# A change to a kernel

A Trainium2 kernel in Tile. Each change is traced through the code before it is run; then its result is given, and at the end why.

## The inputs

From the reference program:

~~~python
D_MODEL = 2048
BATCH = 1
SEQ = 256
DEPTH = 1
DEC_BATCH = 8
DEC_SEQ = 8
PAST_LEN = 2048
PAGE_SIZE = 128
W_A = D_MODEL // 4
N_HEADS_A = 4
CONV_K = 31
W_B = D_MODEL // 4
N_HEADS_B = 4
HEAD_B = W_B // N_HEADS_B
CHUNK = 128
W_C = D_MODEL // 2
SSM_GROUP = 16
N_GROUPS_C = W_C // SSM_GROUP
SSM_STATE = 64
W_MIX = W_A + W_B + W_C
D_IN = 2 * W_A + 2 * W_B + W_C
D_FF = -(-(8 * D_MODEL) // (3 * 256)) * 256
EPS = 1e-6
LOG_DT_MIN = -6.907755
LOG_DT_MAX = -2.302585
kernel_name = "hymba_conv_gmlp_s5_decode_step"
_first_inputs = setup_inputs
_narrow_inputs = setup_inputs
~~~

The reference program's inputs, by name, type and shape:

~~~text
x_prompt: float32 [1, 256, 2048]
x_sample: float32 [8, 8, 2048]
state_conv: float32 [1, 8, 30, 512]
state_ssm_re: float32 [1, 8, 64, 64]
state_ssm_im: float32 [1, 8, 64, 64]
g_mix: float32 [1, 2048]
w_in: float32 [1, 2048, 3072]
conv_w: float32 [1, 31, 512]
conv_b: float32 [1, 512]
ln_a_g: float32 [1, 512]
ln_a_b: float32 [1, 512]
ln_v_g: float32 [1, 512]
ln_v_b: float32 [1, 512]
w_s: float32 [1, 4, 128, 128]
b_s: float32 [1, 4, 128]
a_re: float32 [1, 64, 64]
a_im: float32 [1, 64, 64]
log_dt: float32 [1, 64]
b_re: float32 [1, 64, 64, 16]
b_im: float32 [1, 64, 64, 16]
c_re: float32 [1, 64, 16, 64]
c_im: float32 [1, 64, 16, 64]
d_skip: float32 [1, 64, 16]
w_glu: float32 [1, 64, 16, 32]
b_glu: float32 [1, 64, 32]
w_out: float32 [1, 2048, 2048]
g_ffn: float32 [1, 2048]
w_gu: float32 [1, 2048, 11264]
w_down: float32 [1, 5632, 2048]
g_final: float32 [2048]
~~~

## The kernel

This version passes the check below. Parts that the changes do not touch are left out, as marked.

~~~python
import math
from contextlib import ExitStack
import concourse.bass as bass
import concourse.tile as tile
from concourse import mybir
from concourse.masks import make_identity
F32 = mybir.dt.float32
F32R = mybir.dt.float32r
I32 = mybir.dt.int32
AF = mybir.ActivationFunctionType
ALU = mybir.AluOpType
PSUM = bass.MemoryType.PSUM
NT = 320
NP = 256
KC = 16
EPS = 1e-6
MAGIC = 12582912.0
# ... lines 18 to 24 stand in the diff
def build(nc, tc, I, O):
    with ExitStack() as ctx:
        ctx.enter_context(tc.manual_schedule())
        _build(ctx, nc, tc, I, O)
class Vec:
    def __init__(self, v):
        self.v, self.t = v, 0.0
# ... lines 32 to 36 left out
    def tensor_tensor(self, out, a, b, op):
        self._add(out, 0.068, 0.00104)
        return self.v.tensor_tensor(out, a, b, op=op)
    def scalar_tensor_tensor(self, out, a, s, b, op0, op1):
        self._add(out, 0.129, 0.00104)
        return self.v.scalar_tensor_tensor(out, a, s, b, op0=op0, op1=op1)
    def tensor_scalar(self, out, a, s1, s2, op0, op1=None):
        self._add(out, 0.129, 0.0006)
        if op1 is None:
            return self.v.tensor_scalar(out, a, s1, s2, op0=op0)
        return self.v.tensor_scalar(out, a, s1, s2, op0=op0, op1=op1)
    def tensor_copy(self, out, a):
        self._add(out, 0.068, 0.00104)
        return self.v.tensor_copy(out, a)
# ... lines 51 to 59 left out
class Wait:
    def __init__(self, n):
        self.n = n
class Task:
    def __init__(self, prio, gen):
        self.prio, self.gen, self.due, self.done = prio, gen, 0, False
class Side:
    def __init__(self, vec):
        self.vec, self.live, self.now, self.pe = vec, [], 0, 0.0
    def add(self, prio, gen):
        t = Task(prio, gen)
        self.live.append(t)
        self.live.sort(key=lambda x: x.prio)
        return t
    def step(self, t):
        try:
            y = next(t.gen)
        except StopIteration:
            t.done = True
            self.live.remove(t)
            return None
        if isinstance(y, Wait):
            t.due = self.now + y.n
# ... lines 83 to 97 stand in the diff
            self.now += 1
            for t in list(self.live):
                if t.due <= self.now and not t.done:
                    self.step(t)
    def finish(self, t):
        self.until(lambda: t.done)
def _build(ctx, nc, tc, I, O):
    A, G, T = nc.scalar, nc.gpsimd, nc.tensor
    V = Vec(nc.vector)
    side = Side(V)
    wp = ctx.enter_context(tc.tile_pool(name="w", bufs=3))
    ap4 = ctx.enter_context(tc.tile_pool(name="a4", bufs=12))
    kp = ctx.enter_context(tc.tile_pool(name="k", bufs=1))
    dp = ctx.enter_context(tc.tile_pool(name="d", bufs=2, space=bass.MemoryType.DRAM))
    pacc = ctx.enter_context(tc.tile_pool(name="pacc", bufs=3, space=PSUM))
    psm = ctx.enter_context(tc.tile_pool(name="psm", bufs=2, space=PSUM))
    psc = ctx.enter_context(tc.tile_pool(name="psc", bufs=3, space=PSUM))
    mixers = ExitStack()
    mp = mixers.enter_context(tc.tile_pool(name="mix", bufs=1))
    def acc():
        return pacc.tile([128, 512], F32, tag="acc", name="acc")
    def sm():
        return psm.tile([128, 512], F32, tag="sm", name="sm")
    def sc():
        return psc.tile([128, 512], F32, tag="sc", name="sc")
    def a4(dt, name):
        return ap4.tile([128, 4, NT], dt, tag="a4", name=name)
# ... lines 125 to 130 stand in the diff
        if u < len(units):
            d = units[u]
            d["raw"] = wp.tile([128, d["n"]], F32, tag="raw", name="raw")
            nc.sync.dma_start(d["raw"], d["src"])
    def split_hi(u):
        if u < len(units):
            d = units[u]
            d["hi"] = wp.tile([128, d["n"]], F32R, tag="hi", name="hi")
            A.activation(d["hi"], d["raw"], AF.Copy)
    def split_lo(u):
# ... lines 141 to 154 stand in the diff
            def pre():
# ... lines 156 to 162 stand in the diff
                    k = u + j
                    mm3(box.ps[:, :NT], hi[:, j * 128:(j + 1) * 128], lo[:, j * 128:(j + 1) * 128], r[k][0], r[k][1],
                        k == 0, k == n - 1)
            return pre, mm
        out = []
        for u in range(0, n, 8):
            m = min(8, n - u)
            pre, mm = make(u, m)
            out.append((src[:, u * 128:(u + m) * 128], m * 128, mm, m * 0.408, pre,
                        (lambda: post(box.ps[:, :NT])) if u + m == n else None))
        return out
# ... lines 174 to 179 stand in the diff
    def x_load(q, j, n):
        nc.sync.dma_start(xs[q][:, j:j + n, :], I["xT"][:, 4 * q + j:4 * q + j + n, :])
    prm = tmp("t2", (128, 256))[:, 0:96].rearrange("p (a b) -> p a b", a=3)
    nc.gpsimd.dma_start(prm, I["s5p"])
    cv = tmp("cv", (128, 4, 3))
    nc.gpsimd.dma_start(cv, I["cv"])
    bgl = tmp("bgl", (128, 8, 2))
    nc.gpsimd.dma_start(bgl, I["bgl"])
    cw = tmp("cw", (128, 4, 31))
    nc.gpsimd.dma_start(cw, I["cw"])
    dsk = tmp("dsk", (128, 8))
    nc.gpsimd.dma_start(dsk, I["dsk"])
    bld = tmp("lnv", (128, 2, 32, 16))
    nc.gpsimd.dma_start(bld, I["s5b"])
# ... lines 194 to 201 stand in the diff
    make_identity(nc, ident)
    bds, zpads = [], []
    for i in range(2):
        b_ = tmp(f"zpad{i}", (128, 30 + NT))
        G.memset(b_[:, 0:30], 0.0)
        zpads.append(b_)
    for i in range(2):
        b_ = tmp(f"bd{i}", (128, 2, 4, 5, 2, 16))
        G.memset(b_, 0.0)
        bds.append(b_)
    bbd = tmp("bbd", (128, 2, 4, 2, 16))
    G.memset(bbd, 0.0)
    kpad = tmp("kpad", (128, 7 * 32))
    G.memset(kpad[:, 0:96], 0.0)
    cent = kp.tile([128, 128], F32, name="cent")
    id32 = kp.tile([128, 32], F32, name="id32")
# ... lines 218 to 220 left out
        A.activation(r0, var, AF.Abs_reciprocal_sqrt, bias=epst[:, 0:1], scale=1.0 / n)
        t = pool.tile(shape, F32, tag=big + "1", name=big + "1")
        A.activation(t, r0, AF.Square, scale=SQH / math.sqrt(n))
# ... lines 224 to 229 left out
        V.scalar_tensor_tensor(r, t, 1.5, r0, op0=SUB, op1=MULT)
        yield None
        return r
    E = G
# ... lines 234 to 245 left out
        E.tensor_scalar(out, x, MAGIC, None, op0=ADD)
        E.tensor_scalar(out, out, MAGIC, None, op0=SUB)
# ... lines 248 to 253 left out
        E.tensor_scalar(t, a, s, None, op0=op0)
        E.tensor_tensor(out, t, b, op=op1)
# ... lines 256 to 258 left out
        E.tensor_scalar(n, xc, 1.4426950408889634, None, op0=MULT)
# ... lines 260 to 263 left out
        E.tensor_scalar(p, r, cs[0], None, op0=MULT)
        for c in cs[1:]:
            stt(p, p, c, r, ADD, MULT)
        E.tensor_scalar(n, n, 127.0, 8388608.0, op0=ADD, op1=MULT)
# ... lines 268 to 272 left out
    ld, ar, ai = prm[:, 0, :], prm[:, 1, :], prm[:, 2, :]
    dt = exp_(ld)
    da, th = pt(), pt()
    E.tensor_tensor(da, dt, ar, op=MULT)
    E.tensor_tensor(th, dt, ai, op=MULT)
# ... lines 278 to 284 left out
    rr, r2, sp = pt((128, 2, 32)), pt((128, 2, 32)), pt((128, 2, 32))
# ... lines 286 to 292 left out
    E.tensor_tensor(r2, rr, rr, op=MULT)
    cs = [(-1) ** (k // 2) / math.factorial(k) for k in range(15, 1, -2)]
    E.tensor_scalar(sp, r2, cs[0], None, op0=MULT)
# ... lines 296 to 299 left out
    E.tensor_scalar(hf, k5, 0.5, None, op0=MULT)
    round_(fr, hf)
    E.tensor_tensor(fr, hf, fr, op=SUB)
    E.tensor_tensor(fr, fr, fr, op=MULT)
    E.tensor_scalar(fr[:, 0, :], fr[:, 0, :], -8.0, 1.0, op0=MULT, op1=ADD)
    E.tensor_scalar(fr[:, 1, :], fr[:, 1, :], 8.0, 1.0, op0=MULT, op1=SUB)
    E.tensor_tensor(sp, sp, fr, op=MULT)
# ... lines 307 to 312 left out
    def cmul(o, x, y):
        E.tensor_tensor(u1, pw[:, 0, x, :], pw[:, 0, y, :], op=MULT)
        E.tensor_tensor(u2, pw[:, 1, x, :], pw[:, 1, y, :], op=MULT)
        E.tensor_tensor(pw[:, 0, o, :], u1, u2, op=SUB)
# ... lines 317 to 319 left out
    cmul(2, 1, 1)
    cmul(3, 2, 1)
    cmul(4, 2, 2)
    a4r = tmp("a4r", (128, 2, 32))
    a4i = tmp("a4i", (128, 2, 32))
    for i in range(2):
        E.tensor_copy(a4r[:, i, :], pw[:, 0, 4, :])
# ... lines 327 to 337 stand in the diff
        V.reciprocal(rd, den)
        V.tensor_tensor(d2, den, rd, op=MULT)
        V.tensor_scalar(d2, d2, -1.0, 2.0, op0=MULT, op1=ADD)
        V.tensor_tensor(rd, rd, d2, op=MULT)
    def k_params():
        abi = pw[:, 1, 1, :]
        E.tensor_scalar(pr, pw[:, 0, 1, :], 1.0, None, op0=SUB)
        E.tensor_tensor(u1, pr, ar, op=MULT)
        E.tensor_tensor(u2, abi, ai, op=MULT)
        E.tensor_tensor(u1, u1, u2, op=ADD)
        E.tensor_tensor(kk[:, 0, :], u1, rd, op=MULT)
        E.tensor_tensor(u1, abi, ar, op=MULT)
        E.tensor_tensor(u2, pr, ai, op=MULT)
        E.tensor_tensor(u1, u1, u2, op=SUB)
        E.tensor_tensor(kk[:, 1, :], u1, rd, op=MULT)
    def bc(x, n=16):
        return x.unsqueeze(len(x.shape)).to_broadcast(list(x.shape) + [n])
    xh, xl = [a4(F32R, "xh") for _ in range(4)], [a4(F32R, "xl") for _ in range(4)]
    hrows = [(xh[k // 4][:, k % 4, :], xl[k // 4][:, k % 4, :]) for k in range(KC)]
    def x_split(q, a=0, b=4):
        for j in range(a, b):
# ... lines 359 to 376 stand in the diff
        S["rstd"] = yield from inv_sqrt(mp, pv[:, :NT], [128, NT], "rs", False, 16.0)
        pc = sm()
        for b_, o in enumerate((0, 128, 192)):
            T.matmul(pc[:, b_:b_ + 1], ssq[:, o:o + 128], ones128[:, 0:1], start=True, stop=True)
        yield Wait(2)
        S["rcol"] = yield from inv_sqrt(mp, pc[:, 0:3], [128, 3], "rc", False, 16.0)
    stage = [None] * 8
    S["of"] = 0
    def out_tile():
        while S["of"] == 6:
            yield Wait(1)
        S["of"] += 1
        return tmp("of", bufs=6)
    def post_gate(h):
        def f(ps):
            side.until(lambda: "rstd" in S)
            gs = S["gs", h] = tmp("gs", bufs=2)
            V.tensor_tensor(gs, ps, S["rstd"], op=MULT)
            A.activation(gs, gs, AF.Tanh, scale=0.5)
        return f
    def post_val(h):
        def f(ps):
            side.until(lambda: h < 2 or ("zp", h - 2) in S)
            vs = tmp("vs")
            V.scalar_tensor_tensor(vs, ps, 0.5, S["rstd"], op0=MULT, op1=MULT)
            V.scalar_tensor_tensor(zpads[h % 2][:, 30:30 + NT], S["gs", h], 1.0, vs, op0=ADD, op1=MULT)
            side.add(5 + h, mix_a(h))
        return f
    def mix_a(h):
# ... lines 406 to 417 left out
        for k in range(31):
            src = zp[:, :, k:k + 8, :].rearrange("p i r s -> p i (r s)")
# ... lines 420 to 428 left out
        V.tensor_tensor(f[0], f[0], f[1], op=ADD)
# ... lines 430 to 437 left out
    def mix_a_tail(h, yc):
        sq = tmp("sqa")
# ... lines 440 to 442 left out
        T.matmul(var[:, :NT], ones128, sq, start=True, stop=True)
        side.pe += 0.53
        yield Wait(2)
        r = yield from inv_sqrt(mp, var[:, :NT], [128, NT], None, True)
        V.tensor_tensor(r, yc[:, :NT], r, op=MULT)
        t = tmp("sqa")
        A.activation(t, r, AF.Tanh, scale=nhg[:, h, :], bias=hb[:, h, :])
        A.activation(r, r, AF.Identity, scale=nhg[:, h, :], bias=hb[:, h, :])
        yield Wait(2)
        V.scalar_tensor_tensor(t, t, 1.0, r, op0=ADD, op1=MULT)
        o = yield from out_tile()
        A.activation(o[:, 0:NP].rearrange("p (s i r) -> p i r s", s=8, i=4),
                     t[:, 0:NP].rearrange("p (i r s) -> p i r s", i=4, r=8), AF.Copy)
        A.activation(o[:, NP:].rearrange("p (s t) -> p t s", s=8), t[:, NP:].rearrange("p (t s) -> p t s", t=8), AF.Copy)
# ... lines 457 to 464 stand in the diff
            if ct == 0:
                S["U"] = tmp("U", (128, 8, 4, 80))
            us, U = tmp("zc", (128, 4, 80), bufs=2), S["U"]
            V.tensor_tensor(us, ps.rearrange("p (q j) -> p j q", j=4),
                            S["rstd"].rearrange("p (q j) -> p j q", j=4), op=MULT)
# ... lines 470 to 482 stand in the diff
        w1, w2 = w12[:, 0], w12[:, 1]
        kr, ki = bc(kk[:, 0, :]), bc(kk[:, 1, :])
        for o, x, y, op in ((0, 0, 1, SUB), (1, 1, 0, ADD)):
            V.tensor_tensor(w1, kr, bld[:, x], op=MULT)
            yield None
            V.tensor_tensor(w2, ki, bld[:, y], op=MULT)
            yield "gap"
            V.tensor_tensor(bb[:, o], w1, w2, op=op)
# ... lines 491 to 519 stand in the diff
        for k in (ct, ct + 1):
            if k < 8 and ("craw", k) not in S:
                S["craw", k] = tmp("craw", (128, 2, 4, 16), bufs=2)
                nc.gpsimd.dma_start(S["craw", k], I["s5c"][:, :, 4 * k:4 * k + 4, :])
        return S["craw", ct]
    def c_glu_w(ct):
# ... lines 526 to 565 stand in the diff
                    yield Wait(1)
                U = S["U"]
                for ri in range(2):
                    pe = sc()
                    for p in range(4):
                        T.matmul(pe[:, 80 * p:80 * p + 80], ps[ri][:, p, :], U[:, ct, p, :], start=True, stop=True)
# ... lines 572 to 636 stand in the diff
            for p in range(4):
                o = py[:, 80 * p:80 * p + 80]
                T.matmul(o, cat(bd[:, 0, p, 1:5]), H[:, 0, 4 * i + p, 0:80], start=True, stop=False)
                T.matmul(o, cat(bd[:, 1, p, 1:5]), H[:, 1, 4 * i + p, 0:80], start=False, stop=False)
                T.matmul(o, Tt[:, p, :], U[:, i, p, :], start=False, stop=True)
            side.pe += 1.65
# ... lines 643 to 655 stand in the diff
        for ct in range(8):
            while side.now < S.get(("z due", ct), 1e9):
                yield Wait(1)
            zf = S["zc", ct].rearrange("p a b -> p (a b)")
            wg = c_glu_w(ct)
            pa, pg = sc(), sc()
            T.matmul(pa[:, :NT], wg[:, 0], zf, start=True, stop=True)
            T.matmul(pg[:, :NT], wg[:, 1], zf, start=True, stop=True)
            del S["zc", ct]
            S["glu"] = ct + 1
            side.pe += 1.07
            t1, t2 = tmp("g1"), tmp("g2")
            A.activation(t1, pa[:, :NT], AF.Identity, scale=0.5, bias=hbgl[:, ct, 0:1])
            A.activation(t2, pg[:, :NT], AF.Tanh, scale=0.5, bias=hbgl[:, ct, 1:2])
            yield Wait(3)
# ... lines 671 to 677 stand in the diff
            yield Wait(2)
            V.tensor_tensor(l, o, h.bitcast(F32), op=SUB)
# ... lines 680 to 687 stand in the diff
        nc.gpsimd.dma_start(wst, I["wst"])
        for h in range(4):
            G.affine_select(wst[:, h, 0:128], wst[:, h, 0:128], pattern=[[1, 128]], base=0, channel_multiplier=-1,
                            compare_op=ALU.is_ge, fill=0.0)
            G.affine_select(wst[:, h, 128:192], wst[:, h, 128:192], pattern=[[1, 64]], base=64, channel_multiplier=-1,
                            compare_op=ALU.is_ge, fill=0.0)
    def v_pre(u):
        def f():
            if u == 0:
                S["pv"] = [acc() for _ in range(3)]
        return f
    def v_mm(u):
        def f(hi, lo, a, b):
            for j in range(a // 4, b // 4):
                k = 2 * u + j
                rh, rl = hrows[k]
                c = slice(512 * j, 512 * j + 512)
                for p, o in zip(S["pv"], (0, 128, 192)):
                    T.matmul(p, rh[:, o:o + 128], hi[:, c], start=k == 0, stop=False)
                    T.matmul(p, rl[:, o:o + 128], hi[:, c], start=False, stop=False)
# ... lines 708 to 714 stand in the diff
        S["b"] = side.add(2, b_task())
    def b_task():
        yield Wait(2)
        while "lnv" not in S:
            yield Wait(1)
        vt = S["vt"]
# ... lines 721 to 727 left out
        rv = yield from inv_sqrt(mp, mv[:, :, 1], [128, 3], "rv", False)
        for b in range(3):
            V.tensor_scalar(vt[:, b], vt[:, b], mv[:, b, 0:1], rv[:, b:b + 1], op0=SUB, op1=MULT)
            yield None
        for i, op in enumerate((MULT, ADD)):
            for b in range(3):
                V.tensor_tensor(vt[:, b], vt[:, b], S["lnv"][:, i], op=op)
                yield None
        nc.gpsimd.dma_start(O["ncv"], vt[64:128, 2])
# ... lines 737 to 743 stand in the diff
            T.matmul(px[:, 128:256], vt[:, 1, c], wst[:, h, 0:128], start=True, stop=True)
# ... lines 745 to 763 stand in the diff
        if "xa" not in X:
            side.until(lambda: "crows" in S)
            X["xa"] = [a4(F32, "xa") for _ in range(4)]
            X["row"] = [X["xa"][k // 4][:, k % 4, :] for k in range(KC)]
            side.add(4, split_ab())
    def split_ab():
        rows = X["ab"] = [None] * 8
        t = [(a4(F32R, "oh"), a4(F32R, "ol")) for _ in range(2)]
        todo = list(range(8))
        while todo:
            ready = [j for j in todo if stage[j] is not None]
            if not ready:
                yield Wait(1)
# ... lines 777 to 790 left out
    Q = {}
    def need_ab():
        if "hh" not in Q:
            side.until(lambda: not side.live)
            mixers.close()
            fp = Q["fp"] = ctx.enter_context(tc.tile_pool(name="ffn", bufs=1))
            Q["hh"] = [fp.tile([128, 4, NT], F32R, tag=f"hh{i}", name=f"hh{i}") for i in range(4)]
            Q["hl"] = [fp.tile([128, 4, NT], F32R, tag=f"hl{i}", name=f"hl{i}") for i in range(4)]
            Q["rows"] = [(Q["hh"][k // 4][:, k % 4, :], Q["hl"][k // 4][:, k % 4, :]) for k in range(KC)]
            Q["ss"] = [fp.tile([128, NT], F32, name="ss2"), fp.tile([128, NT], F32, name="ss3")]
    def add_sq(s, x, m):
        q = Q["fp"].tile([128, NT], F32, tag="sq", name="sq", bufs=2)
        A.activation(q, x, AF.Square)
        if m == 0:
            V.tensor_copy(s, q)
        else:
# ... lines 807 to 812 stand in the diff
            V.tensor_tensor(x, ps, x, op=ADD)
            V.tensor_tensor(x, x, xr, op=ADD)
            g = gcols[:, 1, m:m + 1]
            h, l = Q["rows"][m]
            A.activation(h, x, AF.Copy, scale=g)
            V.scalar_tensor_tensor(l, x, g, h.bitcast(F32), op0=MULT, op1=SUB)
            add_sq(Q["ss"][0], x, m)
            if m == 15:
                Q["pv"] = sm()
                T.matmul(Q["pv"][:, :NT], ones128, Q["ss"][0], start=True, stop=True)
        return f
    def rstd2():
        if "rstd" not in Q:
# ... lines 826 to 833 left out
    def post_g(f):
        def fn(ps):
            gs = Q["g", f] = Q["fp"].tile([128, NT], F32, tag="fg", name="fg", bufs=2)
# ... lines 837 to 839 left out
    def post_up(f):
        def fn(ps):
# ... lines 842 to 848 left out
            ub = fp.tile([128, NT], F32, tag="fu", name="fu", bufs=2)
            V.tensor_tensor(ub, ps, Q["rstd"], op=MULT)
            V.tensor_tensor(ub, ub, Q["g", f], op=MULT)
            h, l = Q["cur"][0][:, f % 4, :], Q["cur"][1][:, f % 4, :]
            A.activation(h, ub, AF.Copy)
            V.tensor_tensor(l, ub, h.bitcast(F32), op=SUB)
            frows[f] = (h, l)
        return fn
    def post_d(b, m):
        def fn(ps):
            x = X["row"][m]
            V.tensor_tensor(x, ps, x, op=ADD)
            if b == 2:
                add_sq(Q["ss"][1], x, m)
        return fn
    g0, v0 = a_units(0)
# ... lines 865 to 873 stand in the diff
    for u in range(8):
        unit(I["wv"][u], 1024, v_mm(u), 3.84, v_pre(u), v_post if u == 7 else None)
    for h in range(4):
        add_tile(I["win"][16 + h], lambda: hrows, post_u(h))
    for m in range(16):
        add_tile(I["wout"][m][:, 1024:2048], lambda: S["crows"], post_oc(m), need=need_c)
    for m in range(16):
        add_tile(I["wout"][m][:, 0:1024], lambda: X["ab"], post_oab(m), need=need_ab)
    def gate_up(b):
        for f in range(*FF_BLOCKS[b]):
            add_tile(I["wgu"][f], lambda: Q["rows"], post_g(f))
            add_tile(I["wgu"][44 + f], lambda: Q["rows"], post_up(f))
    def down(b):
        f0, f1 = FF_BLOCKS[b]
        for m in range(16):
            add_tile(I["wdn"][m][:, f0 * 128:f1 * 128], lambda: [frows[f] for f in range(f0, f1)], post_d(b, m))
    gate_up(0)
    gate_up(1)
    down(0)
    gate_up(2)
    down(1)
    down(2)
# ... lines 896 to 906 stand in the diff
    x_split(0, 2, 4)
    x_split(1)
    split_hi(1)
# ... lines 910 to 926 stand in the diff
                A.activation(id32[s, :], ident[s, s], AF.Copy)
            A.activation(hbgl, bgl, AF.Copy, scale=0.5)
# ... lines 929 to 940 stand in the diff
            d["pre"]()
        n = d["n"] // 128
        for i in range(4):
            d["mm"](d["hi"], d["lo"], n * i // 4, n * i // 4 + n // 4)
            side.pe += d["cost"] / 4
            side.run()
        for k in ("raw", "hi", "lo", "mm", "pre", "post"):
# ... lines 948 to 951 left out
    T.matmul(Q["pv"][:, :NT], ones128, Q["ss"][1], start=True, stop=True)
    del Q["rstd"]
# ... lines 954 to 957 left out
_OUT = {
    "yT": (128, 16, 320), "ncp": (4, 128, 30), "ncs": (4, 128, 240), "nss": (128, 2, 32, 9), "ncv": (64, 512),
}
def layout(i):
# ... lines 962 to 982 left out
    bs = f["b_s"][0]
    a["bs"] = np.concatenate([bs, np.tile(bs[:, :8], (1, 8))], 1)
    ws = f["w_s"][0]
    wst = np.zeros((128, 4, 192), np.float32)
# ... lines 987 to 1000 left out
    wg = f["w_glu"][0].reshape(8, 8, 16, 2, 16)
# ... lines 1002 to 1016 left out
def kernel(**inputs):
# ... lines 1018 to 1021 left out
    I = {k: nc.dram_tensor(f"in_{k}", v.shape, F32, kind="ExternalInput").ap() for k, v in arrays.items()}
    O = {k: nc.dram_tensor(f"out_{k}", s, F32, kind="ExternalOutput").ap() for k, s in _OUT.items()}
# ... lines 1024 to 1027 left out
~~~

## The check

Each version is built for the chip and then run in the instruction-level simulator with its race detector on. The run must end, and the outputs must be finite and agree with the reference within bounds. A version can fail by a data race, a semaphore race, a deadlock, NaN or inf, wrong values, a read of memory that it has not written, or a refusal by the build. The simulator fills memory that was never written with NaN and refuses most reads of bytes that still belong to an earlier tile. Tile gives a tile its slot at its first write; tiles of one tag take their slots in the order in which the code first writes them, while other ready work may be reordered; a deadlock over slots is found when the kernel is built. The race detector takes semaphore waits and drains, with what follows from them, as order. Queue order serves between TensorE's matmuls and transposes, except in the row-tile case below; on another engine it does not order a compute instruction's write after an earlier compute instruction's read, whatever the distance. It also counts as data races, when nothing orders them, two engines on one PSUM bank and 32-partition quadrant, reads included; two matmuls from different row tiles of one tiling mode into one bank and quadrant; and two Pool instructions in which different Q7 cores both read or both write the same 16 partitions, the cores being counted from each operand's start partition. A wait on an engine's compute instruction covers its earlier compute instructions. Most reads of SBUF or PSUM bytes last written under another tensor's name are refused, padding included.

## Change 1, to the kernel above

~~~diff
--- before.py
+++ after.py
@@ -18,7 +18,7 @@
 MULT, ADD, SUB = ALU.mult, ALU.add, ALU.subtract
 FF_BLOCKS = [(0, 16), (16, 32), (32, 44)]
 SQH = math.sqrt(0.5)
-LAT = 7
+GAP = 3
 def window(ap, off, dims):
     base = ap[:, 0:1]
     return bass.AP(tensor=base.tensor, offset=base.offset + off, ap=[list(base.ap[0])] + [list(d) for d in dims])
@@ -83,15 +83,21 @@
         return y
     def run(self):
         self.now += 1
+        for t in list(self.live):
+            if t.prio < 1 and t.due <= self.now and not t.done:
+                self.step(t)
         skip = None
-        while True:
-            ready = [t for t in self.live if t.due <= self.now]
-            if not ready or self.vec.t > self.pe:
+        while self.vec.t <= self.pe:
+            ready = [t for t in self.live if t.due <= self.now and t.prio >= 1]
+            if not ready:
                 break
             t = ready[0]
-            if t is skip and len(ready) > 1:
-                t = ready[1]
-            skip = ready[0] if self.step(t) == "gap" and t is ready[0] else None
+            if t is skip:
+                if len(ready) > 1 and ready[1].prio < GAP:
+                    t = ready[1]
+                else:
+                    self.vec.t += 0.13
+            skip = t if self.step(t) == "gap" else None
         self.vec.t = max(self.vec.t, self.pe - 1.0)
     def until(self, cond):
         while not cond():
@@ -125,6 +131,7 @@
     def tmp(tag, shape=(128, NT), dt=F32, bufs=1):
         return mp.tile(list(shape), dt, tag=tag, name=tag, bufs=bufs)
     units = []
+    S = {}
     def unit(src, n, mm, cost, pre=None, post=None):
         units.append(dict(src=src, n=n, mm=mm, cost=cost, pre=pre, post=post))
     def load(u):
@@ -141,14 +148,17 @@
         if u < len(units):
             d = units[u]
             d["lo"] = wp.tile([128, d["n"]], F32R, tag="lo", name="lo", bufs=2)
-            V.tensor_tensor(d["lo"], d["raw"], d["hi"].bitcast(F32), op=SUB)
+            n = d["n"] // 2 if "share" in S else d["n"]
+            if n < d["n"]:
+                G.tensor_tensor(d["lo"][:, n:], d["raw"][:, n:], d["hi"][:, n:].bitcast(F32), op=SUB)
+            V.tensor_tensor(d["lo"][:, :n], d["raw"][:, :n], d["hi"][:, :n].bitcast(F32), op=SUB)
     def mm3(ps, wh, wl, rh, rl, start, stop):
         T.matmul(ps, wh, rh, start=start, stop=False)
         T.matmul(ps, wh, rl, start=False, stop=False)
         T.matmul(ps, wl, rh, start=False, stop=stop)
     class Box:
         ps = None
-    def tile_units(src, rows, post, need=None):
+    def tile_units(src, rows, post, need=None, psum=acc):
         n = src.shape[1] // 128
         box = Box()
         def make(u, m):
@@ -156,7 +166,7 @@
                 if need is not None:
                     need()
                 if u == 0:
-                    box.ps = acc()
+                    box.ps = psum()
             def mm(hi, lo, a, b):
                 r = rows()
                 for j in range(a, b):
@@ -174,6 +184,10 @@
     def add_tile(*a, **k):
         for x in tile_units(*a, **k):
             unit(*x)
+    epst = kp.tile([128, 1], F32, name="epst")
+    nc.vector.memset(epst, EPS)
+    warm = kp.tile([128, 1], F32, name="warm")
+    A.activation(warm, epst, AF.Copy)
     gcols = kp.tile([128, 3, KC], F32, name="gcols")
     nc.sync.dma_start(gcols, I["gcols"])
     xs = [a4(F32, "x") for _ in range(4)]
@@ -194,8 +208,6 @@
     hbgl = tmp("hbgl", (128, 8, 2))
     nhg = tmp("nhg", (128, 4, 1))
     hb = tmp("hb", (128, 4, 1))
-    epst = kp.tile([128, 1], F32, name="epst")
-    G.memset(epst, EPS)
     ones128 = kp.tile([128, 128], F32, name="ones128")
     G.memset(ones128, 1.0 / 128)
     ident = kp.tile([128, 128], F32, name="ident")
@@ -327,11 +339,9 @@
     E.tensor_scalar(a4i[:, 0, :], pw[:, 1, 4, :], -1.0, None, op0=MULT)
     E.tensor_copy(a4i[:, 1, :], pw[:, 1, 4, :])
     pr, kk = pt(), tmp("kk", (128, 2, 32))
-    rdd = tmp("r2", (128, 2, 32))
-    rd = rdd[:, 0]
+    rd = tmp("r10", (128, 2, 16)).rearrange("p a b -> p (a b)")
     def rd_params():
-        dd = tmp("r1", (128, 2, 32))
-        den, d2 = dd[:, 0], dd[:, 1]
+        den, d2 = (tmp(t, (128, 2, 16)).rearrange("p a b -> p (a b)") for t in ("r20", "r21"))
         V.tensor_tensor(den, ar, ar, op=MULT)
         V.tensor_tensor(d2, ai, ai, op=MULT)
         V.tensor_tensor(den, den, d2, op=ADD)
@@ -359,18 +369,26 @@
             g = gcols[:, 0, 4 * q + j:4 * q + j + 1]
             A.activation(xh[q][:, j, :], xs[q][:, j, :], AF.Copy, scale=g)
             V.scalar_tensor_tensor(xl[q][:, j, :], xs[q][:, j, :], g, xh[q][:, j, :].bitcast(F32), op0=MULT, op1=SUB)
-    S = {}
     def norm_task():
-        b = tmp("H", (128, 2, 4, NT))
-        s = b[:, 0]
+        b, c = tmp("H", (128, 2, 4, NT)), tmp("U", (128, 2, 4, NT))
+        sq = [b[:, 0], b[:, 1], c[:, 0], c[:, 1]]
+        s = sq[0]
         for i in range(4):
-            A.activation(b[:, min(i, 1)], xs[i], AF.Square)
-            yield Wait(2)
-            if i:
-                V.tensor_tensor(s, s, b[:, 1], op=ADD)
+            A.activation(sq[i], xs[i], AF.Square)
+            yield Wait(1)
+        V.tensor_tensor(s, s, sq[1], op=ADD)
+        yield Wait(1)
+        V.tensor_tensor(sq[2], sq[2], sq[3], op=ADD)
+        yield Wait(1)
+        V.tensor_tensor(s, s, sq[2], op=ADD)
         V.tensor_tensor(s[:, 0:2, :], s[:, 0:2, :], s[:, 2:4, :], op=ADD)
         V.tensor_tensor(s[:, 0, :], s[:, 0, :], s[:, 1, :], op=ADD)
+        xs.clear()
+        S["m"] = [a4(F32, "m") for _ in range(4)]
+        for t in S["m"][:3]:
+            G.memset(t, 0.0)
         ssq = s[:, 0, :]
+        yield Wait(4)
         pv = sm()
         T.matmul(pv[:, :NT], ones128, ssq, start=True, stop=True)
         yield None
@@ -457,8 +475,9 @@
         S["tail", h] = True
         stage[h] = o
     def a_units(h):
-        return (tile_units(I["win"][8 + 2 * h], lambda: hrows, post_gate(h)),
-                tile_units(I["win"][9 + 2 * h], lambda: hrows, post_val(h)))
+        ps = acc if h else sc
+        return (tile_units(I["win"][8 + 2 * h], lambda: hrows, post_gate(h), psum=ps),
+                tile_units(I["win"][9 + 2 * h], lambda: hrows, post_val(h), psum=ps))
     def post_cu(ct):
         def f(ps):
             side.until(lambda: "rstd" in S)
@@ -470,13 +489,18 @@
             if ct % 2 == 0:
                 S["du"] = dp.tile([128, 2, 4, 80], F32, tag="du", name="du")
             du = S["du"]
-            nc.sync.dma_start(du[:, ct % 2], us)
-            if ct % 2 == 1:
-                for j in range(4):
-                    nc.sync.dma_start(U[32 * j:32 * j + 32, ct - 1:ct + 1],
-                                      du[:, :, j, :].rearrange("(p g) t q -> g t p q", p=4))
-                S["U due", ct // 2] = side.now + LAT
+            side.add(0.1, u_layout(ct, us, du))
         return f
+    def u_layout(ct, us, du):
+        U = S["U"]
+        yield Wait(2)
+        nc.sync.dma_start(du[:, ct % 2], us)
+        if ct % 2 == 1:
+            yield Wait(4)
+            for j in range(4):
+                nc.sync.dma_start(U[32 * j:32 * j + 32, ct - 1:ct + 1],
+                                  du[:, :, j, :].rearrange("(p g) t q -> g t p q", p=4))
+            S["U due", ct // 2] = side.now + 4
     def bb_task():
         bb = S["bb"] = tmp("bb", (128, 2, 32, 16))
         w12 = tmp("wv", (128, 2, 32, 16))
@@ -491,29 +515,32 @@
             yield None
         h0 = S["h0"] = tmp("wv", (128, 1536))[:, 0:512].rearrange("p (a b c) -> p a b c", a=2, b=32)
         nc.gpsimd.dma_start(h0, I["h0"])
-        side.add(1, c_states())
-    def powers(ct, src, p0, step):
+        side.add(0.6, c_states())
+        side.add(0.7, c_mats())
+    def powers(E, bd, ct, src, p0, step, tags):
         n, s0 = (3, 0) if step < 0 else (4, 1)
         sl = slice(p0, None if p0 + n * step < 0 else p0 + n * step, step)
         q = slice(4 * ct, 4 * ct + 4)
-        bd = bds[ct % 2]
         def pb(ri):
             return bc(pw[:, ri, sl, q].rearrange("p s q -> p q s"))
         def xb(ri):
             return src[:, ri].unsqueeze(2).to_broadcast([128, 4, n, 16])
         for o, x, y, op in ((0, 0, 1, SUB), (1, 1, 0, ADD)):
-            v1, v2 = tmp("t1", (128, 4, n, 16)), tmp("t2", (128, 4, n, 16))
-            G.tensor_tensor(v1, pb(0), xb(x), op=MULT)
-            G.tensor_tensor(v2, pb(1), xb(y), op=MULT)
+            v1, v2 = (tmp(t, (128, 320 if t[0] == "g" else 256))[:, 0:64 * n].rearrange("p (a b c) -> p a b c", a=4, b=n) for t in tags)
+            E.tensor_tensor(v1, pb(0), xb(x), op=MULT)
+            yield None
+            E.tensor_tensor(v2, pb(1), xb(y), op=MULT)
+            yield "gap"
             if step > 0:
                 op = ADD if op == SUB else SUB
             for g in range(2):
                 s = slice(64 * g, 64 * g + 64)
-                G.tensor_tensor(bd[s, o, :, s0:s0 + n, g, :], v1[s], v2[s], op=op)
+                E.tensor_tensor(bd[s, o, :, s0:s0 + n, g, :], v1[s], v2[s], op=op)
+            yield None
+    def power0(bd, src, slot):
         for g in range(2):
             s = slice(64 * g, 64 * g + 64)
-            A.activation(bd[s, :, :, 0 if step > 0 else 3, g, :], src[s], AF.Copy)
-        return bd
+            A.activation(bd[s, :, :, slot, g, :], src[s], AF.Copy)
     def cat(x):
         return x.rearrange("p j g c -> p (j g c)")
     def c_raw(ct):
@@ -526,40 +553,29 @@
         for k in (ct, ct + 1):
             if k < 8 and ("wg", k) not in S:
                 S["wg", k] = tmp("wg", (128, 2, 128), bufs=2)
-                nc.gpsimd.dma_start(S["wg", k], I["wglu"][k])
+                nc.sync.dma_start(S["wg", k], I["wglu"][k])
         return S["wg", ct]
-    def c_matrices(ct, bb):
-        for g in range(2):
-            s = slice(64 * g, 64 * g + 64)
-            A.activation(bbd[s, :, :, g, :], bb[s, :, 4 * ct:4 * ct + 4, :], AF.Copy)
-        r = c_raw(ct)
-        G.tensor_scalar(r[:, 1], r[:, 1], -1.0, None, op0=MULT)
-        bd = powers(ct, r, 1, 1)
-        yield Wait(9)
-        pr_ = sc()
-        for p in range(4):
-            for ri in range(2):
-                T.matmul(pr_[32 * p:32 * p + 32, 0:128], bbd[:, ri, p].rearrange("p g c -> p (g c)"),
-                         cat(bd[:, ri, p, 0:4]), start=ri == 0, stop=ri == 1, tile_position=(0, 32 * p))
-        side.pe += 0.6
-        A.activation(kpad[:, 128:224], pr_[:, 32:128], AF.Copy)
-        yield Wait(2)
-        V.scalar_tensor_tensor(kpad[:, 96:128], id32, dsk[:, ct:ct + 1], pr_[:, 0:32], op0=MULT, op1=ADD)
-        Tt = tmp("P", (128, 4, 128), bufs=2)
-        dk = dp.tile([128, 224], F32, tag="dk", name="dk")
-        nc.sync.dma_start(dk, kpad)
-        for j in range(4):
-            nc.sync.dma_start(Tt[32 * j:32 * j + 32],
-                              dk[:, (3 - j) * 32:(3 - j) * 32 + 128].rearrange("(p g) x -> g p x", p=4))
-        return bd, Tt
+    def c_inputs():
+        src = S["src"] = [S["bb"][:, :, 4 * ct:4 * ct + 4, :] for ct in range(8)]
+        for ct in range(8):
+            while ct - S["T"] >= 2:
+                yield Wait(1)
+            for _ in powers(G, bds[ct % 2], ct, src[ct], 3, -1, ("t1", "t2")):
+                yield Wait(1)
+            S["b due", ct] = side.now + 2
+        S["P"] = True
     def c_states():
-        bb = S["bb"]
         H = S["H"] = tmp("H", (128, 2, 32, 81))
-        F = tmp("F", (128, 2, 32, 9))
+        S["F"] = tmp("F", (128, 2, 32, 9))
+        S["scratch"] = tmp("lnv", (128, 2, 2, 32, 8))
         G.memset(H[:, :, :, 0], 0.0)
-        bd = [powers(ct, bb[:, :, 4 * ct:4 * ct + 4, :], 3, -1) for ct in range(2)]
-        yield Wait(6)
+        side.add(0.59, c_inputs())
         for i in range(9):
+            while i < 8 and side.now < S.get(("b due", i), 1e9):
+                yield Wait(1)
+            if i < 8:
+                power0(bds[i % 2], S["src"][i], 3)
+                yield Wait(1)
             ct = i - 1
             if ct >= 0:
                 while side.now < S.get(("U due", ct // 2), 1e9):
@@ -572,65 +588,120 @@
                     A.activation(H[:, ri, 4 * ct:4 * ct + 4, 1:81], pe[:, :NT].rearrange("p (a q) -> p a q", a=4),
                                  AF.Copy)
                 side.pe += 1.1
+                if ct == 3:
+                    side.add(1, recurrence(0))
+                    side.add(0.4, c_out())
             if i < 8:
                 ps = []
                 for ri in range(2):
                     pt_ = sc()
                     for p in range(4):
-                        T.transpose(pt_[:, 128 * p:128 * p + 128], cat(bd[i % 2][:, ri, p, 0:4]), ident)
+                        T.transpose(pt_[:, 128 * p:128 * p + 128], cat(bds[i % 2][:, ri, p, 0:4]), ident)
                     P = tmp("P", (128, 4, 128), bufs=2)
                     A.activation(P, pt_.rearrange("p (a b) -> p a b", a=4), AF.Copy)
                     ps.append(P)
                 side.pe += 0.45
-                if i < 6:
-                    bd[i % 2] = powers(i + 2, bb[:, :, 4 * i + 8:4 * i + 12, :], 3, -1)
-                yield Wait(5)
-        side.add(1.5, c_mats())
+                S["T"] = i + 1
+                yield Wait(2)
+        S["E"] = True
         yield Wait(2)
-        V.tensor_copy(F.rearrange("p a b c -> p (a b) c"), H[:, :, :, 64:81:2].rearrange("p a b c -> p (a b) c"))
+        side.add(1.1, recurrence(1))
+    def recurrence(k):
+        h = slice(16 * k, 16 * k + 16)
+        H, F = S["H"][:, :, h], S["F"][:, :, h]
+        h0, ar, ai = S["h0"][:, :, h], a4r[:, :, h], a4i[:, :, h]
+        V.tensor_copy(F, H[:, :, :, 64:81:2])
         yield None
-        V.tensor_copy(H[:, :, :, 64:80:2].rearrange("p a b c -> p (a b) c"), S["h0"].rearrange("p a b c -> p (a b) c"))
-        S["h0 done"] = True
+        V.tensor_copy(H[:, :, :, 64:80:2], h0)
+        S["h0", k] = True
         yield None
         for q in range(1, 64):
             dst = F[:, :, :, 0] if q == 63 else H[:, :, :, q + 1]
-            r1, r2_ = tmp("r1", (128, 2, 32)), tmp("r2", (128, 2, 32))
-            V.tensor_tensor(r1, a4r, H[:, :, :, q], op=MULT)
-            V.tensor_tensor(r2_, a4i, H[:, ::-1, :, q], op=MULT)
+            r1, r2_ = tmp(f"r1{k}", (128, 2, 16)), tmp(f"r2{k}", (128, 2, 16))
+            V.tensor_tensor(r1, ar, H[:, :, :, q], op=MULT)
+            V.tensor_tensor(r2_, ai, H[:, ::-1, :, q], op=MULT)
             V.tensor_tensor(r1, r1, dst, op=ADD)
             yield "gap"
             V.tensor_tensor(dst, r1, r2_, op=ADD)
             yield "gap"
-        ar8, ai8 = bc(a4r, 8), bc(a4i, 8)
-        wv = tmp("lnv", (128, 2, 2, 32, 8))
+        ar8, ai8 = bc(ar, 8), bc(ai, 8)
+        wv = S["scratch"]
         for m in range(2):
             s_ = H[:, :, :, 64 + m:80:2]
             dst = F[:, :, :, 1:9] if m else H[:, :, :, 65:81:2]
-            r1, r2_ = wv[:, 0], wv[:, 1]
+            r1, r2_ = wv[:, 0, :, h], wv[:, 1, :, h]
             V.tensor_tensor(r1, ar8, s_, op=MULT)
+            yield None
             V.tensor_tensor(r2_, ai8, s_[:, ::-1], op=MULT)
+            yield None
             V.tensor_tensor(r1, r1, dst, op=ADD)
             yield "gap"
             V.tensor_tensor(dst, r1, r2_, op=ADD)
             yield "gap"
-        nc.gpsimd.dma_start(O["nss"], F)
-        S["rec"] = True
-        b_load()
-        side.add(1, c_out())
-    S["y"], S["glu"], S["mats"] = 0, 0, {}
+        S["rec", k] = True
+        if k:
+            nc.gpsimd.dma_start(O["nss"], S["F"])
+            S["lnv"] = tmp("lnv", (128, 2, 512))
+            nc.gpsimd.dma_start(S["lnv"], I["lnv"].partition_broadcast(128))
+    S["y"], S["glu"], S["T"], S["pow0"], S["mats"] = 0, 0, 0, 0, {}
     def c_mats():
-        c_raw(0)
-        yield Wait(4)
+        bb, m = S["bb"], S.pop("m")
+        two = m[3].rearrange("p a b -> p (a b)")
+        bd = [t.rearrange("p a b -> p (a b)").rearrange("p (r q s g c) -> p r q s g c", r=2, q=4, s=5, g=2)
+              for t in m[:3]] + [bds[k % 2] for k in range(5)]
+        raw = {}
+        def pool():
+            while "P" not in S:
+                yield Wait(1)
+            c_raw(0)
+            yield Wait(4)
+            for ct in range(8):
+                while S["pow0"] < ct:
+                    yield Wait(1)
+                raw[ct] = r = c_raw(ct)
+                while ct >= 3 and "E" not in S or ct >= 5 and S["y"] < ct - 1:
+                    yield Wait(1)
+                G.tensor_scalar(r[:, 1], r[:, 1], -1.0, None, op0=MULT)
+                for _ in powers(G, bd[ct], ct, r, 1, 1, ("g1", "g2") if ct < 5 else ("t1", "t2")):
+                    yield Wait(1)
+                S["pow due", ct] = side.now + 2
+        side.add(0.69, pool())
         for ct in range(8):
-            while ct - S["y"] >= 2:
+            for g in range(2):
+                s = slice(64 * g, 64 * g + 64)
+                A.activation(bbd[s, :, :, g, :], bb[s, :, 4 * ct:4 * ct + 4, :], AF.Copy)
+            while side.now < S.get(("pow due", ct), 1e9):
                 yield Wait(1)
-            S["mats"][ct] = yield from c_matrices(ct, S["bb"])
-            S["mat due", ct] = side.now + LAT
+            power0(bd[ct], raw[ct], 0)
+            S["pow0"] = ct + 1
+            yield Wait(1)
+            pr_ = sc()
+            for q in range(4):
+                for ri in range(2):
+                    T.matmul(pr_[32 * q:32 * q + 32, 0:128], bbd[:, ri, q].rearrange("p g c -> p (g c)"),
+                             cat(bd[ct][:, ri, q, 0:4]), start=ri == 0, stop=ri == 1, tile_position=(0, 32 * q))
+            side.pe += 0.6
+            A.activation(kpad[:, 128:224], pr_[:, 32:128], AF.Copy)
+            yield Wait(2)
+            V.scalar_tensor_tensor(kpad[:, 96:128], id32, dsk[:, ct:ct + 1], pr_[:, 0:32], op0=MULT, op1=ADD)
+            if ct < 2:
+                Tt = two[:, 512 * ct:512 * ct + 512].rearrange("p (a b) -> p a b", a=4)
+            else:
+                Tt = tmp("Tt", (128, 4, 128)) if ct in (2, 5) else tmp("P", (128, 4, 128), bufs=2)
+            dk = dp.tile([128, 224], F32, tag="dk", name="dk")
+            yield Wait(2)
+            nc.sync.dma_start(dk, kpad)
+            yield Wait(4)
+            for j in range(4):
+                nc.sync.dma_start(Tt[32 * j:32 * j + 32],
+                                  dk[:, (3 - j) * 32:(3 - j) * 32 + 128].rearrange("(p g) x -> g p x", p=4))
+            S["mats"][ct] = bd[ct], Tt
+            S["mat due", ct] = side.now + 4
     def c_out():
         H, U = S["H"], S["U"]
-        side.add(0.5, c_glu())
+        side.add(0.3, c_glu())
         for i in range(8):
-            while side.now < S.get(("mat due", i), 1e9) or i - S["glu"] >= 2:
+            while side.now < S.get(("mat due", i), 1e9) or i - S["glu"] >= 2 or ("rec", i // 4) not in S:
                 yield Wait(1)
             bd, Tt = S["mats"].pop(i)
             py = sc()
@@ -643,13 +714,17 @@
             S["y"] = i + 1
             z = tmp("z", (128, 4, 80))
             A.activation(z, py[:, :NT].rearrange("p (a q) -> p a q", a=4), AF.Gelu_apprx_tanh)
-            zc = S["zc", i] = tmp("zc", (128, 4, 80), bufs=2)
-            dz = dp.tile([128, 4, 80], F32, tag="dz", name="dz")
-            nc.sync.dma_start(dz, z)
-            for p in range(4):
-                nc.sync.dma_start(zc[32 * p:32 * p + 32], dz[:, p, :].rearrange("(j g) q -> g j q", j=4))
-            S["z due", i] = side.now + LAT + 1
-            yield Wait(2)
+            side.add(0.2, z_layout(i, z))
+            yield Wait(3)
+    def z_layout(i, z):
+        zc = S["zc", i] = tmp("zc", (128, 4, 80), bufs=2)
+        dz = dp.tile([128, 4, 80], F32, tag="dz", name="dz")
+        yield Wait(2)
+        nc.sync.dma_start(dz, z)
+        yield Wait(4)
+        for p in range(4):
+            nc.sync.dma_start(zc[32 * p:32 * p + 32], dz[:, p, :].rearrange("(j g) q -> g j q", j=4))
+        S["z due", i] = side.now + 4
     def c_glu():
         crows = []
         c_glu_w(0)
@@ -671,7 +746,9 @@
             o = tmp("oc")
             V.scalar_tensor_tensor(o.rearrange("p (q j) -> p j q", j=4), t2.rearrange("p (j q) -> p j q", j=4), 1.0,
                                    t1.rearrange("p (j q) -> p j q", j=4), op0=ADD, op1=MULT)
-            if ct % 4 == 0:
+            if ct in (0, 4):
+                while S["y"] < (2 if ct == 0 else 4):
+                    yield Wait(1)
                 oh, ol = a4(F32R, "oh"), a4(F32R, "ol")
             h, l = oh[:, ct % 4, :], ol[:, ct % 4, :]
             A.activation(h, o, AF.Copy)
@@ -680,8 +757,6 @@
             crows.append((h, l))
         S["crows"] = crows
     def b_load():
-        S["lnv"] = tmp("lnv", (128, 2, 512))
-        nc.gpsimd.dma_start(S["lnv"], I["lnv"].partition_broadcast(128))
         S["bs"] = tmp("bs", (128, 4, 192))
         nc.gpsimd.dma_start(S["bs"], I["bs"].partition_broadcast(128))
         wst = S["wst"] = tmp("wst", (128, 4, 192))
@@ -708,7 +783,7 @@
                     T.matmul(p, rh[:, o:o + 128], lo[:, c], start=False, stop=k == 15)
         return f
     def v_post():
-        side.until(lambda: "h0 done" in S)
+        side.until(lambda: ("h0", 1) in S)
         vt = S["vt"] = tmp("wv", (128, 3, 512))
         for b in range(3):
             A.activation(vt[:, b], S["pv"][b], AF.Copy, scale=S["rcol"][:, b:b + 1])
@@ -737,7 +812,7 @@
         for h in range(4):
             while ("u", h) not in S:
                 yield Wait(1)
-            wst, ub = S["wst"], S["u", h]
+            wst, o = S["wst"], S["u", h]
             px = sc()
             c = slice(128 * h, 128 * h + 128)
             T.matmul(px[:, 0:128], vt[:, 0, c], wst[:, h, 0:128], start=True, stop=True)
@@ -745,19 +820,19 @@
             T.matmul(px[:, 256:320], vt[:, 2, c], wst[:, h, 128:192], start=True, stop=True)
             side.pe += 0.6
             yield Wait(2)
-            o = yield from out_tile()
-            V.tensor_tensor(o[:, 0:NP].rearrange("p (a b) -> p a b", a=2), px[:, 0:NP].rearrange("p (a b) -> p a b", a=2),
+            b = tmp("gs", bufs=2)
+            V.tensor_tensor(b[:, 0:NP].rearrange("p (a b) -> p a b", a=2), px[:, 0:NP].rearrange("p (a b) -> p a b", a=2),
                             S["bs"][:, h, None, 0:128].to_broadcast([128, 2, 128]), op=ADD)
-            V.tensor_tensor(o[:, NP:], px[:, NP:NT], S["bs"][:, h, 128:192], op=ADD)
-            yield "gap"
-            V.tensor_tensor(o, o, ub, op=MULT)
+            V.tensor_tensor(b[:, NP:], px[:, NP:NT], S["bs"][:, h, 128:192], op=ADD)
+            V.tensor_tensor(o, o, b, op=MULT)
             stage[4 + h] = o
             yield None
     def post_u(h):
         def f(ps):
-            side.until(lambda: h < 2 or stage[2 + h] is not None)
-            ub = S["u", h] = tmp("gs", bufs=2)
-            V.tensor_tensor(ub, ps, S["rstd"], op=MULT)
+            side.until(lambda: S["of"] < 6)
+            S["of"] += 1
+            o = S["u", h] = tmp("of", bufs=6)
+            V.tensor_tensor(o, ps, S["rstd"], op=MULT)
         return f
     X = {}
     def need_c():
@@ -807,6 +882,7 @@
             V.tensor_tensor(s, s, q, op=ADD)
     def post_oab(m):
         def f(ps):
+            S.pop("share", None)
             x, fp = X["row"][m], Q["fp"]
             xr = fp.tile([128, NT], F32, tag="xr", name="xr", bufs=3)
             nc.gpsimd.dma_start(xr, I["xT"][:, m, :])
@@ -865,9 +941,12 @@
     for a, b in zip(g0, v0):
         unit(*a)
         unit(*b)
+    for t in a_units(1):
+        for x in t:
+            unit(*x)
     for ct in range(8):
         add_tile(I["win"][ct], lambda: hrows, post_cu(ct))
-    for h in range(1, 4):
+    for h in range(2, 4):
         for t in a_units(h):
             for x in t:
                 unit(*x)
@@ -896,11 +975,11 @@
     x_load(0, 0, 2)
     load(0)
     x_load(0, 2, 2)
+    x_load(1, 0, 4)
     load(1)
-    x_load(1, 0, 4)
-    load(2)
     x_load(2, 0, 4)
     x_load(3, 0, 4)
+    load(2)
     x_split(0, 0, 2)
     split_hi(0)
     split_lo(0)
@@ -910,17 +989,19 @@
     posts = []
     V.t = 0.0
     for u, d in enumerate(units):
-        if u >= 6 or "rstd" in S:
+        load(u + 3)
+        if u >= 10 or "rstd" in S:
             for f in posts:
                 f()
             posts = []
         if d["post"]:
             posts.append(d["post"])
         split_lo(u + 1)
-        split_hi(u + 2)
-        load(u + 3)
         if u == 0:
             x_split(2)
+            x_split(3)
+        split_hi(u + 2)
+        if u == 0:
             V.tensor_tensor(cent, ident, ones128, op=SUB)
             for p in range(4):
                 s = slice(32 * p, 32 * p + 32)
@@ -929,12 +1010,15 @@
             A.activation(nhg, cv[:, :, 1:2], AF.Copy, scale=-0.5)
             A.activation(hb, cv[:, :, 2:3], AF.Copy, scale=0.5)
         if u == 1:
-            x_split(3)
-            side.add(0, norm_task())
+            side.add(1, norm_task())
         if u == 1:
             rd_params()
         if u == 3:
             k_params()
+        if u == 8:
+            b_load()
+        if u == 16:
+            S["share"] = True
         if u == 11:
             side.add(0, bb_task())
         if d["pre"]:
~~~

### Trace

1. The diff in order.
- `LAT` becomes `GAP`. `run` steps every task with prio below 1 on each trip and fills a gap only from prio below 3.
- `split_lo` shares its columns with Pool; `tile_units` takes `psum`.
- `epst` moves to Vector and `warm` is new. `rd`, `den` and `d2` take tags r10, r20, r21.
- `norm_task` squares into H and U and takes four `m` tiles from a4.
- `a_units(0)` uses the `sc` banks; U layout becomes a task.
- `powers` takes an engine. `c_inputs`, `c_states`, two `recurrence` tasks, `c_mats` and `pool` replace the old chain.
- `c_out`, `z_layout` and `c_glu` get new waits. `b_load` moves to unit 8, and `post_u` writes into tag "of".
- Unit order, load order and the `share` switch change.

2. a4, 12 slots. `xs`, `xh` and `xl` take all 12. `m` is first written by `G.memset` after the last `xs` readers: `x_split(2)` and `x_split(3)` run at u == 0, before `side.add(1, norm_task())` at u == 1, and the squares precede `xs.clear()`. So the memsets take x's slots. `m[3]` is first written by the Tt DMAs of ct 0. Could `oh` and `ol` starve? At ct 0, `while S["y"] < (2 if ct == 0 else 4)` puts them after the y matmuls of 0 and 1, which are the last readers of m[0], m[1] and m[3]; two slots are needed and three are free. At ct 4, y ≥ 4 covers m[2], giving two again. Closed.

3. Contents of `m`. A tile has 4*320 = 1280 elements; r2 q4 s5 g2 c16 = 1280. The memset covers tiles 0 to 2, `powers` writes slots 1..4 of the diagonal blocks and `power0` slot 0, so the matmul reads 0:4 and 1:5 are written. `two` needs 1024 of 1280, and each Tt is written on partitions 32j for j 0..3 over 512 elements before use. No unwritten byte.

4. `bds` reuse. In `c_inputs`, ct waits while `ct - S["T"] >= 2`, so ct 2 waits for T = 1, the transposes of chunk 0. In `pool`, ct ≥ 3 waits for "E", after the last transpose. For ct = 5 (bds[0], held by 3), `S["y"] < ct - 1` waits for y = 4, so y 3 is done. ct 7 waits for y = 6. The values are not overwritten early.

5. `craw`, two buffers. `c_raw(ct)` loads ct+1 over ct-1; the loop first waits for `S["pow0"] < ct` to end, and pow0 = ct is set after `power0` of ct-1. The negation in place precedes `powers` and `power0`. Closed. Tag P: ct 3, 4, 6 and 7 come after E, so the state tiles are read; ct 6 needs y ≥ 5, which frees 3's; ct 7 needs y ≥ 6. Tag Tt: ct 5 has y ≥ 4, so 2's is read.

6. Recurrence halves. `h` is 0:16 or 16:32. `recurrence(0)` starts after ct == 3 is evacuated, so H columns 1:81 for groups 0..15 exist; column 0 is memset. `c_out` waits for `("rec", i // 4)`, and chunk i reads groups 4i..4i+3, which matches. `S["scratch"]` shares tag lnv with `bld` (1024 elements each); `S["lnv"]` is taken only when k = 1 ends, with k = 0 started earlier at a lower prio, so its reads come first. `h0` in tag wv: `v_post` waits for `("h0", 1)`, issued after half 0. Each `r1{k}` tag has one buffer and is reused on Vector in order; Tile supplies the waits.

7. `z`, one buffer. `c_out` yields Wait(3). `z_layout` at 0.2 is first stepped on the next trip, is due at now+3, and sorts before `c_out` at 0.4, so the DMA read of z is written before the next z. Likewise `us` in zc: the DMA follows by about three trips, while `post_cu(ct+2)` is four units, about sixteen trips, later. Closed.

8. PSUM. a_units(0) holds two `sc` banks and a_units(1) two `acc`. cu 0 takes the third `acc` at u 8, and at u 10 the posts are flushed before the next pre. `c_states` cannot start before u 11. Later, `pr_` and `px` are each held over Wait(2), and `c_glu` takes two more of three `sc` banks at once. Could all four coincide? Only if the hold of `pr_` at ct 6 or 7 meets a hold of `px` on the trip of a `c_glu` step. The printed lines do not forbid it; it is a narrow coincidence.

9. Legality. `G.tensor_tensor` in `split_lo` and `powers` has SBUF operands only; the Trainium skill's PSUM page bars Pool from PSUM only. Half-partition Pool writes to `bds` keep the form they had; the `m` memsets lie many trips earlier and Tile waits on them. `split_lo` writes both halves before the matmul.

10. Space. g1 and g2 are 320 elements as in `c_glu`; t1 and t2 are 256; U as norm scratch is 10240 bytes, equal to U's 2560 elements. Tt adds 2 KiB and `warm` is tiny. The total cannot be formed from the printed lines.

11. Tag "of", six buffers. `post_u` now does `side.until(lambda: S["of"] < 6)` and then counts up. The tails take four and the u's four. Who counts down? The only printed task that consumes stages is `split_ab`, added by `need_c`, which runs in the first wout pre, after `post_u(3)`. So can post_u(3) meet a count of 6? It has three u's; it would need three tails finished by about u 48. The `mix_a` tasks that lead to the tails have prio 5 and up, are barred from gap filling by `GAP`, and yield to both recurrences (63 steps of four Vector operations each) and to `b_task` at prio 2. A rough Vector budget up to u 48 is about 190 against about 230 of work, so heads 2 and 3 would be short of their tails. The bound of two tails is probably met, with little margin; the lines of `mix_a` that set its cost, and the decrement itself, are left out.

12. Weights. `load(u+3)` overwrites raw u, whose `split_lo` ran during u-1; `split_hi(u+2)` reuses the hi of u-1, whose matmuls are issued. The early `load(2)` has its own buffer.

13. Weighing. No data, value or unwritten-read fault appears. The riskiest new access is `oh`/`ol` in m's slots, closed by the wait on `S["y"]`. The remaining doubt is a hang: the "of" count in post_u(3), or `sc` slots. Neither is certain. A pass is the likelier forecast.

Verdict before the run: it passes the check (chance of passing: 63 in 100).

### Result

The version passed the check.

## Why change 1 passed

A near version deadlocked:

~~~text
DeadlockException: Deadlock detected!
Tile craw_2506 (needed by I-2507, InstDMACopy from kernel.py::550) is waiting for a slot of tag 'craw' (without tag= or offset=, a tile's tag is its name) of pool 'mix' (bufs=2); all of that tag's slots are held by craw_2227, craw_2376.
Tile raw_2606 (needed by I-2607, InstDMACopy from kernel.py::141) is waiting for a slot of tag 'raw' (without tag= or offset=, a tile's tag is its name) of pool 'w' (bufs=3); all of that tag's slots are held by raw_2363, raw_2466, raw_2548.
If the tiles on a line above must be live at the same time, raise bufs= for their tag or give some of them another tag.
  line 1105, in kernel: with tile.TileContext(nc) as tc:
~~~

From that version to this one:

~~~diff
--- before.py
+++ after.py
@@ -644,7 +644,7 @@
             S["lnv"] = tmp("lnv", (128, 2, 512))
             nc.gpsimd.dma_start(S["lnv"], I["lnv"].partition_broadcast(128))
-    S["y"], S["glu"], S["T"], S["mats"] = 0, 0, 0, {}
+    S["y"], S["glu"], S["T"], S["pow0"], S["mats"] = 0, 0, 0, 0, {}
     def c_mats():
-        bb, m = S["bb"], S["m"]
+        bb, m = S["bb"], S.pop("m")
         two = m[3].rearrange("p a b -> p (a b)")
         bd = [t.rearrange("p a b -> p (a b)").rearrange("p (r q s g c) -> p r q s g c", r=2, q=4, s=5, g=2)
@@ -657,4 +657,6 @@
             yield Wait(4)
             for ct in range(8):
+                while S["pow0"] < ct:
+                    yield Wait(1)
                 raw[ct] = r = c_raw(ct)
                 while ct >= 3 and "E" not in S or ct >= 5 and S["y"] < ct - 1:
@@ -672,4 +674,5 @@
                 yield Wait(1)
             power0(bd[ct], raw[ct], 0)
+            S["pow0"] = ct + 1
             yield Wait(1)
             pr_ = sc()
@@ -745,7 +748,7 @@
                                    t1.rearrange("p (j q) -> p j q", j=4), op0=ADD, op1=MULT)
             if ct in (0, 4):
-                while S["y"] < (2 if ct == 0 else 3):
+                while S["y"] < (2 if ct == 0 else 4):
                     yield Wait(1)
-                oh, ol = (S["m"][k].bitcast(F32R) for k in ((3, 0) if ct == 0 else (1, 2)))
+                oh, ol = a4(F32R, "oh"), a4(F32R, "ol")
             h, l = oh[:, ct % 4, :], ol[:, ct % 4, :]
             A.activation(h, o, AF.Copy)
~~~

The place most easily broken is the two-buffer tag `craw`. `c_raw(ct)` also loads chunk ct+1, which takes the slot of chunk ct-1. That tile's last reader is `power0(bd[ct-1], raw[ct-1])`, issued by `c_mats`, not by `pool`. `pool` spends six one-trip yields per chunk in `powers`. The `c_mats` loop waits 1+2+2+4 = 9 trips, so `pool` gains on it.

In the passing version `while S["pow0"] < ct` stands before `raw[ct] = r = c_raw(ct)`, and `S["pow0"] = ct + 1` follows `power0`. The old tile's last read is therefore written in the code before the load that needs its slot.

The near version lacks both lines. Its message says craw_2506 waits for a slot of tag 'craw' (bufs=2) held by craw_2227 and craw_2376. The load was placed ahead of the read that would free a slot. Which chunk this was is not printed. The raw_2606 line is likely the weight stream stuck behind it. The rule comes from the message and Tile's slot order: a tile's last reader must be able to issue before the write that needs its slot. The `S.pop("m")` and `a4(F32R, "oh")` edits touch another tag, a4, which the message does not name.

On a chip. No chip run of this version is shown, and a pass in the simulator leaves that open.

The trace in hindsight. The forecast was right. Step 5 decided it: it names the craw slot of ct-1 and closes it with the pow0 wait. Step 13 calls `oh`/`ol` the riskiest access; the near run broke on craw.

Step 8 does not list `py = sc()` in `c_out`, which also draws on the three banks, but this does not make it false. `py`, `pa` and `pg` are each read by an activation written before their task yields, so only `pr_` and `px` are held over a yield, and a `c_glu` step runs short only when both are held.

Step 11's "about 190 against about 230" is a guess; it and the missing decrement rest on left-out lines. The build's success settles both deadlock doubts, steps 8 and 11, for this schedule. The other counts checked, such as 1280 elements per `m` tile, 63 recurrence steps and four units between reuses of `zc`, hold.

To carry over. When one task prefetches into a two-buffer tag and a second task issues the old tile's last read, check that a counter set after that read gates the prefetch, and compare the two tasks' yields per turn.
